# A change to a kernel

A Trainium2 kernel in raw Bass. Each change is traced through the code before it is run; then its result is given, and at the end why.

## The inputs

From the reference program:

~~~python
D_MODEL = 1024
BATCH = 1
SEQ = 512
DEPTH = 2
GRID_W = 64
CTX_LEN = 256
N_MIXERS = 4
RMS_EPS = 1e-6
D_FF = 4 * D_MODEL
GA_HEAD_DIM = 128
GA_N_HEADS = D_MODEL // GA_HEAD_DIM
GA_N_KV = 2
GA_GROUP = GA_N_HEADS // GA_N_KV
ROPE_THETA = 10000.0
Q_BLOCK = 128
HY_ORDER = 2
HY_SHORT = 3
HY_FILTER_HIDDEN = 64
HY_BANDS = 16
HY_EMB = 1 + 2 * HY_BANDS
HY_DECAY_SHORT = 0.3
HY_DECAY_LONG = 1.5
HY_TARGET = 1e-2
SSM_D_INNER = 2 * D_MODEL
SSM_HEAD_DIM = 64
SSM_N_HEADS = SSM_D_INNER // SSM_HEAD_DIM
SSM_GROUPS = 4
SSM_D_STATE = 128
SSM_CONV = 3
SSM_CHUNK = 128
SSM_GN = SSM_GROUPS * SSM_D_STATE
SSM_IN_DIM = 2 * SSM_D_INNER + 2 * SSM_GN + 2 * SSM_N_HEADS
NA_HEAD_DIM = 64
NA_N_HEADS = D_MODEL // NA_HEAD_DIM
NA_KH = 8
NA_KW = 16
kernel_name = 'hybrid_dit_interleaved_prefix_ctx'
~~~

The reference program's inputs, by name, type and shape:

~~~text
x: float32 [1, 512, 1024]
c: float32 [1, 1024]
ctx: float32 [1, 256, 1024]
c_ctx: float32 [1024]
ada_w: float32 [2, 1024, 6144]
ada_b: float32 [2, 6144]
norm_g: float32 [2, 4, 1024]
mlp_w1: float32 [2, 1024, 4096]
mlp_w2: float32 [2, 4096, 1024]
ga_w_in: float32 [1, 1024, 1536]
ga_q_gain: float32 [1, 128]
ga_k_gain: float32 [1, 128]
ga_w_out: float32 [1, 1024, 1024]
hy_w_in: float32 [1, 1024, 3072]
hy_conv_w: float32 [1, 3, 3072]
hy_conv_b: float32 [1, 3072]
hy_f_w1: float32 [1, 33, 64]
hy_f_b1: float32 [1, 64]
hy_f_w2: float32 [1, 64, 64]
hy_f_b2: float32 [1, 64]
hy_f_w3: float32 [1, 64, 4096]
hy_f_freq: float32 [1, 2, 64]
hy_skip: float32 [1, 2, 1024]
hy_w_out: float32 [1, 1024, 1024]
ssm_w_in: float32 [0, 1024, 5184]
ssm_conv_w: float32 [0, 3, 3072]
ssm_conv_b: float32 [0, 3072]
ssm_dt_bias: float32 [0, 2, 32]
ssm_a_log: float32 [0, 2, 32]
ssm_d: float32 [0, 32]
ssm_norm_g: float32 [0, 2048]
ssm_w_out: float32 [0, 2048, 1024]
na_w_in: float32 [0, 1024, 3072]
na_rpb: float32 [0, 16, 15, 31]
na_w_out: float32 [0, 1024, 1024]
~~~

## The kernel

This version passes the check below. Parts that the changes do not touch are left out, as marked.

~~~python
import math
from contextlib import ExitStack
import concourse.bass as bass
import concourse.mybir as mybir
import numpy as np
F32 = mybir.dt.float32
F32R = mybir.dt.float32r
ALU = mybir.AluOpType
ACT = mybir.ActivationFunctionType
AX = mybir.AxisListType
P = 128
D = 1024
KC = D // P
NT = 512
NC = 256
NK = NT + NC
KT = NK // P
HD = 128
NH = 8
NKV = 2
GROUP = NH // NKV
QT = NT // P
EPS = 1e-6
FH = 64
# ... lines 25 to 31 stand in the diff
U_QKV = 0
U_OUT0 = U_QKV + QKV_UNITS
U_MLP0 = U_OUT0 + OUT_UNITS
U_HY = U_MLP0 + MLP_UNITS
U_OUT1 = U_HY + HY_UNITS
U_MLP1 = U_OUT1 + OUT_UNITS
UNITS = U_MLP1 + MLP_UNITS
AHEAD = 3
ADA_START = [0, 16, 48, 96]
ADA_RING = 4
ADA_QUARTER = 48 // QUARTERS
# ... lines 43 to 45 left out
CE, CO, SE, SO, CEI, SEI = range(6)
TWO_PI_A = 6.28125
TWO_PI_B = float(np.float32(2 * math.pi - 6.28125))
TWO_PI_C = float(np.float32(2 * math.pi - 6.28125 - TWO_PI_B))
MAGIC = 12582912.0
def build(nc, xT, ctxT, cT, cols, wpack, apack, fw1, fw2, fw3, featsT, decay, tables, consts, ropes, fdram, out):
    with ExitStack() as ctx:
        def sb(name, shape, dt=F32, stack=ctx):
            return stack.enter_context(nc.sbuf_tensor(name, shape, dt))
        def sem(name):
            return ctx.enter_context(nc.semaphore(name))
        raw = sb("raw", [P, 2, D])
        with ExitStack() as area:
            afirst = sb("afirst", [P, 4, D], F32, area)
            crows = sb("crows", [P, 2, D], F32, area)
            cdiag = sb("cdiag", [P, 2, D], F32, area)
        whi = sb("whi", [P, 4, D], F32R)
        wlo = sb("wlo", [P, 4, D], F32R)
        araw = sb("araw", [P, 2, D])
        x = sb("x", [P, KC, NT])
        hhi = sb("hhi", [P, KC, NT], F32R)
        hlo = sb("hlo", [P, KC, NT], F32R)
        ghi = sb("ghi", [P, KC, NT], F32R)
        glo = sb("glo", [P, KC, NT], F32R)
        S = sb("scratch", [P, 12, NT])
# ... lines 71 to 83 left out
        ident, ones, rotm = (cst[:, n, :] for n in range(3))
        y = S[:, 0:KC, :]
        with ExitStack() as area:
            thi = sb("thi", [P, 6, NT], F32R, area)
            tlo = sb("tlo", [P, 6, NT], F32R, area)
            fs = sb("fs", [P, 12, NT], F32, area)
        with ExitStack() as area:
            khi = sb("khi", [P, NKV, NK], F32R, area)
            klo = sb("klo", [P, NKV, NK], F32R, area)
            vhi = sb("vhi", [P, KT, NKV, HD], F32R, area)
            vlo = sb("vlo", [P, KT, NKV, HD], F32R, area)
            phi = sb("phi", [P, 2, KT, 2 * P], F32R, area)
            plo = sb("plo", [P, 2, KT, 2 * P], F32R, area)
        with ExitStack() as area:
            sb("below", [P, 4 * NKV * NK], F32, area)
# ... lines 99 to 104 stand in the diff
            zhi = sb("zhi", [P, 4, NT], F32R, area)
            zlo = sb("zlo", [P, 4, NT], F32R, area)
            es = sb("es", [P, 4, NT], F32, area)
        with ExitStack() as area:
            sb("below2", [P, 12 * NT], F32, area)
            amore = sb("amore", [P, ADA_RING - 2, D], F32, area)
            crow1 = sb("crow1", [P, D], F32, area)
        AB = ctx.enter_context(nc.psum_tensor("bank01", [P, 2, NT], F32))
        B2 = ctx.enter_context(nc.psum_tensor("bank2", [P, NT], F32))
        B3 = ctx.enter_context(nc.psum_tensor("bank3", [P, NT], F32))
        SC = ctx.enter_context(nc.psum_tensor("bank45", [P, 2, NT], F32))
        SD = ctx.enter_context(nc.psum_tensor("bank67", [P, 2, NT], F32))
        SCD = (SC, SD)
# ... lines 118 to 123 left out
        rope_in = sem("rope_in")
        table2_in = sem("table2_in")
# ... lines 126 to 134 left out
        unit_done = sem("unit_done")
        evac_done = sem("evac_done")
# ... lines 137 to 145 left out
        asum_done = sem("asum_done")
# ... lines 147 to 151 left out
        thi_done = sem("thi_done")
        tlo_done = sem("tlo_done")
# ... lines 154 to 161 left out
        fout_done = sem("fout_done")
# ... lines 163 to 173 left out
        h_done = sem("h_done")
        vt_done = sem("vt_done")
        vhi_done = sem("vhi_done")
        vlo_done = sem("vlo_done")
# ... lines 178 to 186 left out
        job_lo = sem("job_lo")
# ... lines 188 to 222 left out
        block = ctx.enter_context(nc.Block())
        FPAIR = ((hhi, hlo), (ghi, glo))
        FE = (fs[:, 8, :], fs[:, 9, :])
# ... lines 226 to 238 stand in the diff
        XH = [S[:, 4 + j % 4, :] for j in range(KC)]
        YC = [y[:, j, :] for j in range(KC)]
        PROB = [S[:, 2 * n:2 * n + 2, :].rearrange("p a b -> p (a b)")[:, 0:NK] for n in range(2)]
        FP, FP_, FQ, FQ_ = (araw[:, n // 2, n % 2 * NT:(n % 2 + 1) * NT] for n in range(4))
        SPEC = (S[:, 10, :], es[:, 2, :], S[:, 11, :], S[:, 8, :])
        def jobs_of(t):
            return [(n, job) for n, job in enumerate(JOBS) if job[0] == t]
        NQ = NH * QT
# ... lines 247 to 252 left out
        def f(ap):
            return ap.bitcast(F32)
        crow = S[:, 6:8, :].rearrange("p a b -> p (a b)")
        def arow_slot(a, k):
            if a < ADA_START[1]:
                return afirst[:, k, :]
            if k < 2:
                return araw[:, k, :]
# ... lines 261 to 275 left out
        def _(sp):
# ... lines 277 to 283 left out
            sp.dma_start(S[:, 0:6, :], tables).then_inc(table_in, 16)
# ... lines 285 to 299 left out
            for q in range(5):
                for ft in range(2):
# ... lines 302 to 306 left out
                    if q == 0:
                        sp.dma_start(raw[:, ft, :], wpack[ft]).then_inc(raw_in[ft], 16)
                    else:
# ... lines 310 to 313 left out
                        sp.wait_ge(fout_done, 4 * m + 4)
                        sp.dma_start(fdram[m], S[:, 0:4, :]).then_inc(filt_out, 16)
            def load_unit(u, s):
                sp.wait_ge(hi_done, u - 1)
                sp.wait_ge(lo_done, u - 1)
                sp.dma_start(raw[:, s, :], wpack[u]).then_inc(raw_in[s], 16)
            def load_units(u0, u1):
                if u0 % 2:
                    load_unit(u0, 1)
                    u0 += 1
                with sp.Fori(0, (u1 - u0) // 2) as i:
                    for s in range(2):
                        load_unit(u0 + 2 * i + s, s)
                if u1 % 2:
                    load_unit(u1 - 1, 0)
            load_units(2, U_OUT0 + 5)
            sp.wait_ge(job_sin, len(ROPE))
            sp.wait_ge(job_cos, len(ROPE))
            sp.wait_ge(job_lo, len(JOBS))
            for a in range(16, 48):
                if a >= 16 + ADA_RING:
                    sp.wait_ge(asum_done, a - ADA_RING + 1)
                sp.dma_start(arow_slot(a, a % ADA_RING), apack[a]).then_inc(arow_in[a % ADA_RING], 16)
            load_units(U_OUT0 + 5, U_MLP0 + 5)
            sp.wait_ge(asum_done, 48)
# ... lines 339 to 348 left out
            with sp.Fori(0, QUARTERS - 1) as q:
# ... lines 350 to 354 left out
                sp.dma_start(out[j], x[:, j, :]).then_inc(x_out, 16)
            sp.wait_ge(filt_out, 8 * 16)
            sp.wait_ge(x_out, KC * 16)
# ... lines 358 to 363 stand in the diff
                if j:
                    own(ins)
                    ins = nc.gpsimd.tensor_tensor(S[:, 7, :], S[:, 7, :], S[:, 6, :], ALU.add)
# ... lines 367 to 370 left out
            for a in range(16):
                pool.wait_ge(arow_in[a % ADA_RING], 16 * (a // ADA_RING + 1))
                if a >= 2:
                    pool.wait_ge(asum_done, a - 1)
                nc.gpsimd.tensor_tensor(cdiag[:, a % 2, :], arow_slot(a, a % ADA_RING), crows[:, 1, :],
                                        ALU.mult).then_inc(amul_done, 1)
                if a == 7:
                    pool.wait_ge(x_in, 16)
# ... lines 379 to 385 stand in the diff
                if r >= 2:
                    pool.wait_ge(job_lo, ROPE[r - 2] + 1)
                nc.gpsimd.tensor_tensor(S[:, 10 + r % 2, :], S[:, 8 + n % 2, :], araw[:, 0, 0:NT],
                                        ALU.mult).then_inc(job_cos, 1)
            pool.wait_ge(crow_done, 5)
            for a in range(16, 48):
                pool.wait_ge(arow_in[a % ADA_RING], 16 * (a // ADA_RING + 1))
                slot = arow_slot(a, a % ADA_RING)
# ... lines 394 to 399 stand in the diff
                        pool.wait_ge(y_done, b // 2 * 32 + 24 + j + 1)
                    dst = S[:, 10 + (j == 0), :]
                    ins = nc.gpsimd.tensor_tensor(dst, y[:, j, :], y[:, j, :], ALU.mult)
# ... lines 403 to 408 left out
            pool.wait_ge(h_done, 3 * KC)
# ... lines 410 to 413 left out
            for k, (o, c) in enumerate(STAGES):
                for ft in range(2):
# ... lines 416 to 420 left out
                    pool.dma_start(araw[:, :, :].rearrange("p a (b n) -> p (a b) n", b=2),
                                   fdram[2 * (2 * c + o) + ft]).then_inc(filt_in, 16)
            y_squares(2)
            pool.wait_ge(h_done, 5 * KC)
# ... lines 425 to 428 left out
        def _(act):
            own = Own(act, own_act)
            A = nc.scalar.activation
            def prep(u, s, r):
                act.wait_ge(raw_in[r], (u - r) * 8 + 16)
                if not isinstance(u, int) or u >= 4:
                    act.wait_ge(unit_done, u - 3)
                A(whi[:, s, :], raw[:, r, :], ACT.Copy).then_inc(hi_done, 1)
# ... lines 437 to 452 left out
            for k in range(2):
                act.wait_ge(sin_arg, k + 1)
                A(S[0:FH, 7 + k, :], S[0:FH, 9, :], ACT.Sin).then_inc(sin_done, 1)
                if k == 0:
                    for v in range(2):
                        act.wait_ge(csum_done, 2 * v + 2)
                        A(crows[:, v, :], SCD[v][:, :, :].rearrange("p a b -> p (a b)"), ACT.Copy).then_inc(crow_done, 2)
                    act.wait_ge(table_in, 16)
                    A(thi[:, :, :], S[:, 0:6, :], ACT.Copy).then_inc(thi_done, 1)
            def filter_his(n):
# ... lines 463 to 470 left out
                A(hi[:, tt, :], FE[n % 2], ACT.Copy).then_inc(eo_hi, 1)
                act.wait_ge(gen_used, 2 * n + 2)
                A(hi[:, 4 + tt, :], FO[n % 2], ACT.Copy).then_inc(eo_hi, 1)
                act.wait_ge(amul_done, n + 1)
                A(cdiag[:, n % 2, :], cdiag[:, n % 2, :], ACT.Copy,
                  accum_out=mods[:, 1, n:n + 1]).then_inc(asum_done, 1)
            def filter_odds(m):
                act.wait_ge(fdft_done, m + 1)
                if m:
                    act.wait_ge(fout_done, 4 * m)
                A(S[:, 10, :], SC[:, 1, :], ACT.Copy).then_inc(fodd_done, 1)
                A(S[:, 11, :], SD[:, 1, :], ACT.Copy).then_inc(fodd_done, 1)
            for q in range(4):
                for ft in range(2):
                    filter_his(4 * q + 2 * ft)
                    filter_his(4 * q + 2 * ft + 1)
                    if q:
                        filter_odds(2 * (q - 1) + ft)
# ... lines 489 to 493 left out
            A(CSQ, ctxs[:, :, :], ACT.Square).then_inc(csq_done, 1)
            act.wait_ge(fdft_done, 6)
# ... lines 496 to 507 stand in the diff
                if t < QKV_UNITS:
                    prep(t + AHEAD, (t + AHEAD) % 4, (t + AHEAD) % 2)
                for n, (_, ps, w, r, key, hi, lo) in jobs_of(t - 2):
                    act.wait_ge(job_full, n + 1)
                    A(hi, S[:, 10 + r % 2, :] if r is not None else S[:, 8 + n % 2, 0:w], ACT.Copy).then_inc(job_hi, 1)
                for n, (_, ps, w, r, key, hi, lo) in jobs_of(t - 1):
                    act.wait_ge(job_ss, n + 1)
                    if n >= 2:
                        act.wait_ge(job_qn, n - 1)
# ... lines 517 to 524 stand in the diff
                    A(S[:, 4 + n % 2, 0:w], ps, ACT.Square).then_inc(job_sq, 1)
                    if n >= 4:
                        act.wait_ge(job_lo, n - 3)
                    ins = A(S[:, n % 4, 0:w], ps, ACT.Copy)
                    if i + 1 < len(jobs_of(t)):
# ... lines 530 to 538 stand in the diff
                    m = (n - 6) // 2
                    act.wait_ge(pv_done, m + 1)
                    A(hhi[:, m // 2, (m % 2) * 2 * P:(m % 2 + 1) * 2 * P], (B2, B3)[m % 2][:, 0:2 * P],
                      ACT.Copy).then_inc(ohi_done, 1)
                m = n - 3
                if 0 <= m < NQ:
# ... lines 545 to 547 left out
                    A(phi[:, m // 2 % 2, :, (m % 2) * P:(m % 2 + 1) * P].rearrange("p (a b) c -> p a b c", a=2),
                      AB[:, :, 0:3 * P].rearrange("p a (b c) -> p a b c", b=3), ACT.Copy).then_inc(phi_done, 1)
                m = n - 1
                if 0 <= m < NQ:
# ... lines 552 to 554 left out
                    A(PROB[m % 2], SCORE[m % 2], ACT.Exp, bias=nmax[:, m % 2:m % 2 + 1],
                      accum_out=rsum[:, m % 2:m % 2 + 1]).then_inc(exp_done, 1)
                if n == 1:
                    act.wait_ge(csum_done, 5)
                    A(crow, AB[:, :, :].rearrange("p a b -> p (a b)"), ACT.Copy).then_inc(crow_done, 1)
                a = n - 4
                if 0 <= a < 32:
                    act.wait_ge(amul_done, a + 17)
                    slot = arow_slot(16, a % ADA_RING)
                    A(slot, slot, ACT.Copy, accum_out=mods[:, 0, 16 + a:17 + a]).then_inc(asum_done, 1)
# ... lines 565 to 584 stand in the diff
                A(S[:, 8, :], B2[:, :], ACT.Sqrt, scale=1.0 / D, bias=epst[:, 0:1]).then_inc(sd_done, 1)
                if b == 3:
                    return
                square_sum(b, x, NT, lambda j: act.wait_ge(x_done, b * KC + j + 1))
                root(b, S[:, 9, :], NT)
                operand_hi(b + 2, hhi, BOUND[b][4], BOUND[b][5], 0, YC, range(KC))
            def quarter(l, q, last=False):
                u0 = (U_MLP0, U_MLP1)[l] + 16 * q
                c0 = l * 32 + 8 * q
                for j in range(8):
                    prep(u0 + j + AHEAD, (j + AHEAD) % 4, (j + AHEAD) % 2)
                    act.wait_ge(unit_done, u0 + j + 1)
# ... lines 597 to 602 left out
                    A(S[:, 8 + j % 2, :], AB[:, j % 2, :], ACT.Relu).then_inc(evac_done, 1)
                    act.wait_ge(evac_done, u0 + j + 1)
                    A(S[:, 10 + j % 2, :], S[:, 8 + j % 2, :], ACT.Square).then_inc(g_full, 1)
                    act.wait_ge(g_full, c0 + j + 1)
                    A(ghi[:, j, :], S[:, 10 + j % 2, :], ACT.Copy).then_inc(ghi_done, 1)
                for j in range(8):
                    u = u0 + 8 + j
                    if not last or u + AHEAD < UNITS:
                        prep(u + AHEAD, (j + AHEAD) % 4, (j + AHEAD) % 2)
                    act.wait_ge(unit_done, u + 1)
                    if j >= 2:
                        act.wait_ge(y_done, c0 + j - 1)
                    A(S[:, 8 + j % 2, :], AB[:, j % 2, :], ACT.Copy).then_inc(evac_done, 1)
            out_units(U_OUT0)
            boundary(0)
            quarter(0, 0)
            with act.Fori(1, QUARTERS) as q:
                quarter(0, q)
            boundary(1)
            def hy_unit(n):
                u = U_HY + n
                act.wait_ge(unit_done, u + 1)
# ... lines 625 to 627 left out
                own(A(centre, AB[:, n % 2, :], ACT.Identity, scale=col[:, C_CW + 24 + n:C_CW + 25 + n],
                      bias=col[:, C_CB + n:C_CB + n + 1]))
                A(es[:, 0, :], AB[:, n % 2, :], ACT.Copy).then_inc(evac_done, 1)
            def hy_prep(n):
                u = U_HY + n + AHEAD
                prep(u, u % 4, u % 2)
# ... lines 634 to 636 left out
            def z_hi(k):
                for tt in range(4):
                    act.wait_ge(zt_done, 4 * k + tt + 1)
                    A(zhi[:, tt, :], SCD[tt // 2][:, tt % 2, :], ACT.Copy).then_inc(zhi_done, 1)
            def skip(k):
                o, c = STAGES[k]
                for j in range(4 * c, 4 * c + 4):
                    A(y[:, j, :], y[:, j, :], ACT.Copy,
                      scale=col[:, C_SK + 8 * o + j:C_SK + 8 * o + j + 1]).then_inc(skip_done, 1)
            def odd_halves(m):
# ... lines 647 to 649 left out
                A(S[:, 9, :], SC[:, 1, :], ACT.Copy).then_inc(odd_done, 1)
                A(S[:, 10, :], SD[:, 1, :], ACT.Copy).then_inc(odd_done, 1)
            def spectrum_hi(m):
                if m % 2 == 0 and m:
                    act.wait_ge(inv_done, 2 * m)
                for e in range(4):
                    act.wait_ge(spec_full, 4 * m + e + 1)
                    A(ghi[:, 2 * e + m % 2, :], SPEC[e], ACT.Copy).then_inc(spec_hi, 1)
# ... lines 658 to 676 left out
            for j in range(KC):
                act.wait_ge(tap_done, 24 if j >= 4 else 20)
                act.wait_ge(unit_done, U_HY + 24)
                A(ghi[:, j, :], y[:, j, :], ACT.Copy).then_inc(z3_hi, 1)
# ... lines 681 to 688 left out
        def _(dve):
# ... lines 690 to 693 left out
            def prep(u, s, r):
                dve.wait_ge(hi_done, u + 1)
                TT(wlo[:, s, :], raw[:, r, :], f(whi[:, s, :]), ALU.subtract).then_inc(lo_done, 1)
# ... lines 697 to 700 left out
            def operand(k, src, buf, rs, gains, hi, lo, l, t, v, js):
                w = hi.shape[2]
                def lo_part(j):
                    dve.wait_ge(hhi_done, k * KC + j + 1)
                    STT(lo[:, j, :], buf[j], shift(l, t, j, v), f(hi[:, j, :]), ALU.add,
                        ALU.subtract).then_inc(h_done, 1)
                for j in js:
                    if k == 0 and j >= 4:
                        dve.wait_ge(h_done, j - 3)
# ... lines 710 to 714 left out
            def modulation(b):
# ... lines 716 to 718 left out
                if b == 0:
                    dve.wait_ge(asum_done, 16)
# ... lines 721 to 723 left out
                elif b == 1:
                    dve.wait_ge(asum_done, 48)
# ... lines 726 to 747 left out
            for v in range(2):
                for k in range(KC):
                    TS(cdiag[:, v, k * P:(k + 1) * P], ident, ce[:, k, v:v + 1], None, ALU.mult).then_inc(cdiag_done, 1)
# ... lines 751 to 770 left out
            dve.wait_ge(thi_done, 1)
            TT(tlo[:, :, :], S[:, 0:6, :], f(thi[:, :, :]), ALU.subtract).then_inc(tlo_done, 1)
            dve.wait_ge(tlo_done, 1)
# ... lines 774 to 793 left out
            def filter_los(n):
# ... lines 795 to 797 left out
                TT(lo[:, tt, :], FE[n % 2], f(hi[:, tt, :]), ALU.subtract).then_inc(eo_lo, 1)
                dve.wait_ge(eo_hi, 2 * n + 2)
                TT(lo[:, 4 + tt, :], FO[n % 2], f(hi[:, 4 + tt, :]), ALU.subtract).then_inc(eo_lo, 1)
            def filter_outs(m):
                dve.wait_ge(fodd_done, 2 * m + 2)
                if m:
                    dve.wait_ge(filt_out, 16 * m)
                TT(S[:, 0, :], SC[:, 0, :], S[:, 10, :], ALU.add).then_inc(fout_done, 1)
                TT(S[:, 1, :], SC[:, 0, :], S[:, 10, :], ALU.subtract).then_inc(fout_done, 1)
                TT(S[:, 2, :], SD[:, 0, :], S[:, 11, :], ALU.add).then_inc(fout_done, 1)
                TT(S[:, 3, :], S[:, 11, :], SD[:, 0, :], ALU.subtract).then_inc(fout_done, 1)
            for q in range(4):
                for ft in range(2):
# ... lines 811 to 817 left out
                    if q:
                        filter_outs(2 * (q - 1) + ft)
            modulation(0)
            inverse_root(0, S[:, 9, :], NT)
            latent = dict(k=0, src=x, buf=XH, rs=S[:, 9, :], gains=gain[:, 0, 0, :], hi=hhi, lo=hlo, l=0, t=0, v=0)
# ... lines 823 to 842 stand in the diff
                        dve.wait_ge(rope_in, 16)
                        dve.wait_ge(job_rot, r + 1)
                        dve.wait_ge(job_qn, n + 1)
                        TT(S[:, n % 4, :], B3[:, :], araw[:, 1, 0:NT], ALU.mult).then_inc(job_sin, 1)
# ... lines 847 to 855 left out
                    TT(lo, full, f(hi), ALU.subtract).then_inc(job_lo, 1)
                for n, (_, ps, w, r, key, hi, lo) in jobs_of(t - 1):
                    dve.wait_ge(job_sd, n + 1)
                    own(nc.vector.reciprocal(S[:, 6 + n % 2, 0:w], S[:, 6 + n % 2, 0:w]))
                    dve.wait_ge(evac_done, t)
                    if n >= 2:
                        dve.wait_ge(job_lo, n - 1)
                    g = col[:, C_KG:C_KG + 1] if key else qg[:, 0:1]
                    STT(S[:, 8 + n % 2, 0:w], S[:, n % 4, 0:w], g, S[:, 6 + n % 2, 0:w], ALU.mult,
                        ALU.mult).then_inc(job_qn, 1)
            for k in range(KC):
                TS(S[:, 4 + k // 4, k % 4 * P:(k % 4 + 1) * P], ident, ce[:, k, 0:1], None,
                   ALU.mult).then_inc(cdiag_done, 1)
            def o_lo(m):
                dve.wait_ge(ohi_done, m + 1)
                cols_ = slice((m % 2) * 2 * P, (m % 2 + 1) * 2 * P)
                TT(hlo[:, m // 2, cols_], (B2, B3)[m % 2][:, 0:2 * P], f(hhi[:, m // 2, cols_]), ALU.subtract).then_inc(olo_done, 1)
            for n in range(NQ + 5):
                m = n - 2
                if 0 <= m < NQ:
# ... lines 876 to 879 left out
                    TS(PROB[m % 2], PROB[m % 2], rinv[:, m % 2:m % 2 + 1], None, ALU.mult).then_inc(p_done, 1)
                m = n - 3
                if 0 <= m < NQ:
                    dve.wait_ge(phi_done, m + 1)
                    for half in range(2):
                        at = slice(3 * half, 3 * half + 3)
                        TT(plo[:, m // 2 % 2, at, (m % 2) * P:(m % 2 + 1) * P],
                           AB[:, half, 0:3 * P].rearrange("p (b c) -> p b c", b=3),
                           f(phi[:, m // 2 % 2, at, (m % 2) * P:(m % 2 + 1) * P]), ALU.subtract).then_inc(plo_done, 1)
                if n < NQ:
# ... lines 890 to 892 left out
                    nc.vector.tensor_reduce(out=nmax[:, n % 2:n % 2 + 1], in_=SCORE[n % 2], op=ALU.max,
                                            axis=AX.X, negate=True).then_inc(nmax_done, 1)
# ... lines 895 to 908 stand in the diff
                inverse_root(nb, S[:, 8, :], NT)
                for j in range(KC):
                    own(STT(y[:, j, :], y[:, j, :], gcol(lg, ng, j), S[:, 8, :], ALU.mult, ALU.mult))
# ... lines 912 to 916 left out
                operand(b + 2, x, YC, S[:, 9, :], gain[:, lo_, no_, :], hhi, hlo, ls, ts, 0, range(KC))
            def quarter(l, q, last=False):
                u0 = (U_MLP0, U_MLP1)[l] + 16 * q
# ... lines 920 to 926 left out
                for j in range(8):
                    prep(u0 + j + AHEAD, (j + AHEAD) % 4, (j + AHEAD) % 2)
                    dve.wait_ge(ghi_done, c0 + j + 1)
                    TT(glo[:, j, :], S[:, 10 + j % 2, :], f(ghi[:, j, :]), ALU.subtract).then_inc(g_done, 1)
                    modulate(j)
                for j in range(8):
                    u = u0 + 8 + j
                    if not last or u + AHEAD < UNITS:
                        prep(u + AHEAD, (j + AHEAD) % 4, (j + AHEAD) % 2)
                    dve.wait_ge(evac_done, u + 1)
# ... lines 937 to 942 left out
                if l == 0:
                    dve.wait_ge(asum1_done, ADA_QUARTER * (q + 1))
                    at = 48 + ADA_QUARTER * q
# ... lines 946 to 952 stand in the diff
            with dve.Fori(1, QUARTERS) as q:
                quarter(0, q)
            modulation(2)
            boundary(1)
            def hy_prep(n):
                u = U_HY + n + AHEAD
                prep(u, u % 4, u % 2)
            def hy_unit(n):
                dve.wait_ge(evac_done, U_HY + n + 1)
# ... lines 962 to 970 left out
            def spectrum_a(m):
# ... lines 972 to 976 left out
                own(TT(c_, SC[:, 0, :], c_, ALU.subtract))
                own(TT(s_, s, SD[:, 0, :], ALU.subtract))
# ... lines 979 to 983 left out
                own(TT(e2, e2, e3, ALU.subtract))
# ... lines 985 to 987 left out
            def spectrum_b(m):
# ... lines 989 to 991 left out
                own(TT(e3, e3, s, ALU.subtract))
# ... lines 993 to 998 left out
                TT(SPEC[1], e2, e3, ALU.subtract).then_inc(spec_full, 1)
                TT(SPEC[2], c, c_, ALU.add).then_inc(spec_full, 1)
                dve.wait_ge(spec_full, 4 * m + 3)
                TT(SPEC[3], c, c_, ALU.subtract).then_inc(spec_full, 1)
                for e in range(4):
                    dve.wait_ge(spec_hi, 4 * m + e + 1)
                    TT(glo[:, 2 * e + m % 2, :], SPEC[e], f(ghi[:, 2 * e + m % 2, :]),
                       ALU.subtract).then_inc(spec_lo, 1)
# ... lines 1007 to 1009 left out
            def z_los(k):
                for tt in range(4):
                    dve.wait_ge(zhi_done, 4 * k + tt + 1)
                    TT(zlo[:, tt, :], SCD[tt // 2][:, tt % 2, :], f(zhi[:, tt, :]), ALU.subtract).then_inc(zlo_done, 1)
# ... lines 1014 to 1035 left out
                    if k < 4 and s < 3:
                        (spectrum_b, spectrum_a, spectrum_b)[s](2 * k + (s + 1) // 2)
                    hy_unit(n + s)
# ... lines 1039 to 1045 stand in the diff
            quarter(1, QUARTERS - 1, last=True)
            boundary(3)
        @block.tensor
        def _(pe):
            mm = nc.tensor.matmul
            def mm3(o, lh, ll, rh, rl, first, last):
                mm(o, lh, rh, start=first, stop=False)
                mm(o, lh, rl, start=False, stop=False)
                return mm(o, ll, rh, start=False, stop=last)
            def unit_ready(u):
                pe.wait_ge(hi_done, u + 1)
                pe.wait_ge(lo_done, u + 1)
                if not isinstance(u, int) or u >= 2:
                    pe.wait_ge(evac_done, u - 1)
            def unit(u, s, o, hi, lo, chunk_ready=None):
                unit_ready(u)
                for k in range(KC):
                    if chunk_ready:
                        chunk_ready(k)
                    w = slice(k * P, (k + 1) * P)
                    ins = mm3(o, whi[:, s, w], wlo[:, s, w], hi[:, k, :], lo[:, k, :], k == 0, k == KC - 1)
                return ins
# ... lines 1068 to 1074 left out
            for v in range(2):
                pe.wait_ge(cdiag_done, KC * (v + 1))
                for half in range(2):
                    mm(SCD[v][:, half, :], ones, cdiag[:, v, half * NT:(half + 1) * NT], start=True,
# ... lines 1079 to 1093 left out
            def filter_dft(m):
# ... lines 1095 to 1097 left out
                pe.wait_ge(tlo_done, 1)
                if m:
                    pe.wait_ge(fout_done, 4 * m)
                else:
                    pe.wait_ge(crow_done, 4)
                for kind, bank in ((CE, SC[:, 0, :]), (CO, SC[:, 1, :]), (SE, SD[:, 0, :]), (SO, SD[:, 1, :])):
                    at = (4 if kind in (SE, SO) else 0) + (2 if kind in (CO, SO) else 0)
                    for kt in range(2):
                        w = slice(kt * 256 + ft * P, kt * 256 + (ft + 1) * P)
                        ins = mm3(bank, thi[:, kind, w], tlo[:, kind, w], hi[:, at + kt, :],
                                  lo[:, at + kt, :], kt == 0, kt == 1)
# ... lines 1109 to 1119 left out
            pe.wait_ge(csq_done, 1)
            pe.wait_ge(sd_done, 1)
            for j in range(KC):
# ... lines 1123 to 1149 stand in the diff
                        pe.wait_ge(job_qn, n + 1)
                        if r:
                            pe.wait_ge(job_sin, r)
                        mm(B3[:, :], rotm, S[:, 8 + n % 2, :], start=True, stop=True).then_inc(job_rot, 1)
                for n, (_, ps, w, r, key, hi, lo) in jobs_of(t - 1):
# ... lines 1155 to 1158 left out
            def prob_values(m):
# ... lines 1160 to 1163 left out
                for kt in range(KT):
                    ins = mm3((B2, B3)[m % 2][:, 0:2 * P], vhi[:, kt, g, :], vlo[:, kt, g, :],
                              phi[:, m % 2, kt, :], plo[:, m % 2, kt, :], kt == 0, kt == KT - 1)
                ins.then_inc(pv_done, 1)
            for n in range(NQ + 4):
                m = n - 3
                if 0 <= m < NQ:
# ... lines 1171 to 1175 left out
                    for kt in range(KT):
                        ins = nc.tensor.transpose(AB[:, kt // 3, kt % 3 * P:(kt % 3 + 1) * P],
                                                  PROB[m % 2][:, kt * P:(kt + 1) * P], ident)
                    ins.then_inc(pt_done, 1)
# ... lines 1180 to 1186 stand in the diff
                    mm3(SCD[n % 2][:, 0, :], ghi[:, h, w], glo[:, h, w], khi[:, g, 0:NT], klo[:, g, 0:NT], True, True)
                    mm3(SCD[n % 2][:, 1, 0:NC], ghi[:, h, w], glo[:, h, w], khi[:, g, NT:NK], klo[:, g, NT:NK],
# ... lines 1189 to 1194 stand in the diff
                    prob_values((n - 5) // 2)
            def boundary(b):
                nb = 2 * b + NORMS_BEFORE
# ... lines 1198 to 1204 left out
            def out_units(u0, hi, lo, ready):
                with pe.Fori(0, OUT_UNITS // 4) as i:
                    for s in range(4):
                        unit(u0 + 4 * i + s, s, AB[:, s % 2, :], hi, lo,
                             ready if s == 0 else None).then_inc(unit_done, 1)
            def quarter(l, q):
                u0 = (U_MLP0, U_MLP1)[l] + 16 * q
                c0 = l * 32 + 8 * q
                for j in range(8):
                    unit(u0 + j, j % 4, AB[:, j % 2, :], hhi, hlo,
                         (lambda k: pe.wait_ge(h_done, (2 + 2 * l) * KC + k + 1)) if j == 0 else None
                         ).then_inc(unit_done, 1)
                for j in range(8):
                    unit(u0 + 8 + j, j % 4, AB[:, j % 2, :], ghi, glo,
                         (lambda k: pe.wait_ge(g_done, c0 + k + 1)) if j == 0 else None).then_inc(unit_done, 1)
            pe.wait_ge(plo_done, 2 * NQ)
            out_units(U_OUT0, hhi, hlo, lambda k: pe.wait_ge(olo_done, NQ // 2))
            boundary(0)
            with pe.Fori(0, QUARTERS) as q:
                quarter(0, q)
            boundary(1)
            def hy_unit(n):
                u = U_HY + n
                unit(u, u % 4, AB[:, n % 2, :], hhi, hlo,
                     (lambda k: pe.wait_ge(h_done, 3 * KC + k + 1)) if n == 0 else None).then_inc(unit_done, 1)
            for n in range(4):
                hy_unit(n)
            def transposes(k):
# ... lines 1233 to 1235 left out
                for tt in range(4):
                    for i in range(4):
                        at = tt // 2 + 256 * (tt % 2)
                        ins = nc.tensor.transpose(SCD[tt // 2][:, tt % 2, i * P:(i + 1) * P],
                                                  y[:, 4 * STAGES[k][1] + i, at:at + 255:2], ident)
                    ins.then_inc(zt_done, 1)
            def forward(k, ft):
                if ft == 0:
                    pe.wait_ge(zlo_done, 4 * k + 4)
                    pe.wait_ge(tlo_done, 4)
                else:
                    pe.wait_ge(spec_free, 2 * k + 1)
                for kind, bank in ((CE, SC[:, 0, :]), (CO, SC[:, 1, :]), (SE, SD[:, 0, :]), (SO, SD[:, 1, :])):
                    at = 2 if kind in (CO, SO) else 0
                    for kt in range(2):
# ... lines 1251 to 1286 left out
            out_units(U_OUT1, ghi, glo, lambda k: pe.wait_ge(z3_lo, k + 1))
            boundary(2)
            with pe.Fori(0, QUARTERS) as q:
                quarter(1, q)
            boundary(3)
def even_first(n):
    return np.concatenate([np.arange(0, n, 2), np.arange(1, n, 2)])
def shape_tables():
    f32 = np.float32
    q = P // 4
    rot = np.zeros((P, P), f32)
# ... lines 1298 to 1300 left out
    consts = np.stack([np.eye(P, dtype=f32), np.ones((P, P), f32), rot], axis=1)
    t = np.arange(NT)
    nf = HD // 4
    inv = (f32(10000.0) ** (-np.arange(nf, dtype=f32) / f32(nf))).astype(f32)
    ar = (t // GRID_W).astype(f32)[None] * inv[:, None]
    ac = (t % GRID_W).astype(f32)[None] * inv[:, None]
    ang = np.concatenate([ar, ar, ac, ac], axis=0)
    ropes = np.stack([np.cos(ang), np.sin(ang)], axis=1).astype(f32)
    tl = np.linspace(0.0, 1.0, NT, dtype=f32)
    w = (f32(2.0 * math.pi) * np.arange(NT, dtype=f32) / f32(NT)).astype(f32)
    bands = np.linspace(1e-4, 15, 16, dtype=f32)
    bw = (bands[:, None] * w[None]).astype(f32)
    feats = np.concatenate([tl[None], np.cos(bw), -np.sin(bw)], axis=0).astype(f32)
    deltas = np.abs(np.linspace(math.log(1e-2) / 0.3, math.log(1e-2) / 1.5, D, dtype=f32))
    window = np.exp(-tl[:, None] * deltas[None]).astype(f32)
    order = even_first(NT)
    window = window[order].reshape(4, P, 2, NT).transpose(2, 0, 1, 3)
    k = np.arange(256)[None]
    m = np.arange(256)[:, None]
    even = np.pi * (2 * k + 1) * (2 * m) / 1024.0
    odd = np.pi * (2 * k + 1) * (2 * m + 1) / 1024.0
    kinds = [np.cos(even), np.cos(odd), np.sin(even), np.sin(odd), np.cos(even).T, np.sin(even).T]
    tables = np.stack([a.astype(f32).reshape(2, P, 256).transpose(1, 0, 2).reshape(P, 512) for a in kinds], axis=1)
    return consts, ropes, np.ascontiguousarray(feats[:, order]), np.ascontiguousarray(window), tables
def units_of(w):
    n = w.shape[1] // P
    return w.reshape(KC, P, n, P).transpose(2, 1, 0, 3).reshape(n, P, D)
def kernel(**inputs):
    import concourse.bacc as bacc
    from concourse.bass_utils import run_bass_kernel_spmd
    a = {k: np.asarray(v) for k, v in inputs.items()}
    f32 = np.float32
    def mlp_units(l):
        w1, w2 = a["mlp_w1"][l], a["mlp_w2"][l]
        parts = []
        for q in range(QUARTERS):
# ... lines 1337 to 1343 stand in the diff
        return v.reshape(-1, P).T
    cols = np.zeros((P, NCOLS), f32)
    cols[:, C_G:C_G + 64] = chunks(a["norm_g"])
# ... lines 1347 to 1355 left out
    consts, ropes, feats, window, tables = shape_tables()
    cT = np.stack([a["c"][0], a["c_ctx"]], axis=-1).reshape(KC, P, 2).transpose(1, 0, 2)
    arrays = {
        "xT": a["x"][0].T.reshape(KC, P, NT).transpose(1, 0, 2),
        "ctxT": a["ctx"][0].T.reshape(KC, P, NC).transpose(1, 0, 2),
        "cT": cT, "cols": cols, "wpack": wpack, "apack": apack,
        "fw1": a["hy_f_w1"][0], "fw2": a["hy_f_w2"][0], "fw3": a["hy_f_w3"][0].reshape(FH, 8, NT),
        "featsT": feats, "decay": window, "tables": tables, "consts": consts, "ropes": ropes,
    }
    arrays = {k: np.ascontiguousarray(v) for k, v in arrays.items()}
    nc = bacc.Bacc("TRN2", target_bir_lowering=False, num_devices=1)
    args = [nc.dram_tensor(f"in_{k}", v.shape, F32, kind="ExternalInput").ap() for k, v in arrays.items()]
    args.append(nc.dram_tensor("spectra", [8, P, 4, NT], F32, kind="Internal").ap())
    args.append(nc.dram_tensor("outT", [KC, P, NT], F32, kind="ExternalOutput").ap())
# ... lines 1370 to 1372 left out
    return np.ascontiguousarray(o.reshape(D, NT).T)[None]
~~~

## The check

Each version is built for the chip and then run in the instruction-level simulator with its race detector on. The run must end, and the outputs must be finite and agree with the reference within bounds. A version can fail by a data race, a semaphore race, a deadlock, NaN or inf, wrong values, a read of memory that it has not written, or a refusal by the build. The simulator fills memory that was never written with NaN and refuses most reads of bytes that still belong to an earlier tile.

## Change 1, to the kernel above

~~~diff
--- before.py
+++ after.py
@@ -25,7 +25,11 @@
 NFEAT = 33
 GRID_W = 64
 QUARTERS = 4
-QKV_UNITS = 12
+QKV_ORDER = (0, 1, 2, 3, 8, 9, 4, 5, 6, 7, 10, 11)
+QKV_UNITS = len(QKV_ORDER)
+UNIT_Q = [QKV_ORDER.index(h) for h in range(NH)]
+UNIT_K = [QKV_ORDER.index(NH + g) for g in range(NKV)]
+UNIT_V = [QKV_ORDER.index(NH + NKV + g) for g in range(NKV)]
 OUT_UNITS = 8
 MLP_UNITS = QUARTERS * 16
 HY_UNITS = 24
@@ -99,6 +103,9 @@
             chi = sb("chi", [P, KC, NC], F32R, area)
             clo = sb("clo", [P, KC, NC], F32R, area)
             ctxs = sb("ctxs", [P, KC, NC], F32, area)
+        with ExitStack() as area:
+            sb("below3", [P, 4 * NKV * NK + 2 * KC * NC], F32, area)
+            vt = sb("vt", [P, NKV, NK], F32, area)
         with ExitStack() as area:
             t2hi = sb("t2hi", [P, 6, NT], F32R, area)
             t2lo = sb("t2lo", [P, 6, NT], F32R, area)
@@ -226,13 +233,16 @@
         FO = (fs[:, 10, :], S[:, 4, :])
         DEC = (fs[:, 11, :], S[:, 9, :])
         GEN = (AB[:, 0, :], AB[:, 1, :], B2[:, :], B3[:, :])
-        JOBS = []
-        for g in range(NKV):
-            ps = SCD[g]
-            JOBS.append((2 + g, ps[:, 0, :], NT, g, True, khi[:, g, 0:NT], klo[:, g, 0:NT]))
-            JOBS.append((2 + g, ps[:, 1, 0:NC], NC, None, True, khi[:, g, NT:NK], klo[:, g, NT:NK]))
-        for h in range(NH):
-            JOBS.append((4 + h, AB[:, h % 2, :], NT, NKV + h, False, ghi[:, h, :], glo[:, h, :]))
+        JOBS, turn = [], 0
+        for u in range(QKV_UNITS):
+            if u in UNIT_Q:
+                h = UNIT_Q.index(u)
+                JOBS.append((u, AB[:, u % 2, :], NT, turn, False, ghi[:, h, :], glo[:, h, :]))
+            elif u in UNIT_K:
+                g = UNIT_K.index(u)
+                JOBS.append((u, SCD[g][:, 0, :], NT, turn, True, khi[:, g, 0:NT], klo[:, g, 0:NT]))
+                JOBS.append((u, SCD[g][:, 1, 0:NC], NC, None, True, khi[:, g, NT:NK], klo[:, g, NT:NK]))
+            turn += 1
         ROPE = [n for n, job in enumerate(JOBS) if job[3] is not None]
         SCORE = [b[:, :, :].rearrange("p a b -> p (a b)")[:, 0:NK] for b in SCD]
         CSQ = fs[:, 0:4, :].rearrange("p a (b n) -> p (a b) n", b=2)
@@ -358,6 +368,7 @@
         @block.gpsimd
         def _(pool):
             nc.gpsimd.memset(epst[:, :], EPS).then_inc(eps_set, 1)
+            pool.dma_start(araw[:, :, 0:NT], ropes).then_inc(rope_in, 16)
             def x_squares(j):
                 dst = S[:, 6 + (j == 0), :]
                 ins = nc.gpsimd.tensor_tensor(dst, x[:, j, :], x[:, j, :], ALU.mult)
@@ -379,7 +390,6 @@
                     pool.wait_ge(fmlp_done, 2)
                 if a >= 8:
                     x_squares(a - 8)
-            pool.dma_start(araw[:, :, 0:NT], ropes).then_inc(rope_in, 16)
             pool.wait_ge(rope_in, 16)
             for r, n in enumerate(ROPE):
                 pool.wait_ge(job_qn, n + 1)
@@ -394,6 +404,13 @@
                 nc.gpsimd.tensor_tensor(slot, slot, crow, ALU.mult).then_inc(amul_done, 1)
             def y_squares(b):
                 for j in range(KC):
+                    if b == 0 and j in (0, 2, 4):
+                        third = j // 2
+                        if third:
+                            pool.wait_ge(tlo_done, third + 1)
+                        else:
+                            pool.wait_ge(asum_done, 48)
+                        pool.dma_start(S[:, 8:10, :], tables[:, 2 * third:2 * third + 2, :]).then_inc(table2_in, 16)
                     if b % 2 == 0:
                         pool.wait_ge(evac_done, (U_OUT0, U_OUT1)[b // 2] + j + 1)
                     else:
@@ -496,12 +513,12 @@
             operand_hi(0, hhi, 0, 0, 0, XH, range(4))
             filter_odds(6)
             operand_hi(0, hhi, 0, 0, 0, XH, range(4, KC))
+            prep(0, 0, 0)
+            prep(1, 1, 1)
+            filter_odds(7)
             act.wait_ge(css_done, KC)
             A(S[:, 8, 0:NC], B2[:, 0:NC], ACT.Sqrt, scale=1.0 / D, bias=epst[:, 0:1]).then_inc(sd_done, 1)
             operand_hi(1, chi, 0, 0, 1, [ctxs[:, j, :] for j in range(KC)], range(KC))
-            filter_odds(7)
-            prep(0, 0, 0)
-            prep(1, 1, 1)
             act.wait_ge(filt_out, 8 * 16)
             prep(2, 2, 0)
             for t in range(QKV_UNITS + 2):
@@ -517,8 +534,9 @@
                     A(S[:, 6 + n % 2, 0:w], B2[:, 0:w], ACT.Sqrt, scale=1.0 / HD, bias=epst[:, 0:1]).then_inc(job_sd, 1)
                 if t < QKV_UNITS:
                     act.wait_ge(unit_done, t + 1)
-                if t < NKV:
-                    A(PROB[t], SCORE[t], ACT.Copy).then_inc(evac_done, 1)
+                if t in UNIT_V:
+                    g = UNIT_V.index(t)
+                    A(vt[:, g, :], SCORE[g], ACT.Copy).then_inc(evac_done, 1)
                 for i, (n, (_, ps, w, r, key, hi, lo)) in enumerate(jobs_of(t)):
                     if n >= 2:
                         act.wait_ge(job_ss, n - 1)
@@ -530,9 +548,10 @@
                         own(ins)
                     else:
                         ins.then_inc(evac_done, 1)
-                if 1 <= t <= NKV:
-                    act.wait_ge(vt_done, t)
-                    A(vhi[:, :, t - 1, :].rearrange("p (a b) c -> p a b c", a=2),
+                if t - 1 in UNIT_V:
+                    g = UNIT_V.index(t - 1)
+                    act.wait_ge(vt_done, g + 1)
+                    A(vhi[:, :, g, :].rearrange("p (a b) c -> p a b c", a=2),
                       AB[:, :, 0:3 * P].rearrange("p a (b c) -> p a b c", b=3), ACT.Copy).then_inc(vhi_done, 1)
             for n in range(NQ + 5):
                 if n >= 6 and n % 2 == 0:
@@ -565,20 +584,16 @@
             act.wait_ge(olo_done, NQ // 2)
             A(crow1[:, :], crow, ACT.Copy).then_inc(crow_done, 1)
             act.wait_ge(crow_done, 6)
-            act.wait_ge(asum_done, 48)
-            for third in range(3):
-                if third:
-                    act.wait_ge(tlo_done, third + 1)
-                act.dma_start(S[:, 8:10, :], tables[:, 2 * third:2 * third + 2, :]).then_inc(table2_in, 16)
-                act.wait_ge(table2_in, 16 * (third + 1))
-                A(t2hi[:, 2 * third:2 * third + 2, :], S[:, 8:10, :], ACT.Copy).then_inc(thi_done, 1)
             def out_units(u0):
-                with act.Fori(0, OUT_UNITS // 4) as i:
-                    for s in range(4):
-                        u = u0 + 4 * i + s
-                        prep(u + AHEAD, (s + AHEAD) % 4, (s + AHEAD) % 2)
-                        act.wait_ge(unit_done, u + 1)
-                        A(S[:, 4 * i + s, :], AB[:, s % 2, :], ACT.Copy).then_inc(evac_done, 1)
+                for j in range(OUT_UNITS):
+                    u = u0 + j
+                    prep(u + AHEAD, (j + AHEAD) % 4, (j + AHEAD) % 2)
+                    act.wait_ge(unit_done, u + 1)
+                    A(y[:, j, :], AB[:, j % 2, :], ACT.Copy).then_inc(evac_done, 1)
+                    if u0 == U_OUT0 and j in (1, 3, 5):
+                        third = j // 2
+                        act.wait_ge(table2_in, 16 * (third + 1))
+                        A(t2hi[:, 2 * third:2 * third + 2, :], S[:, 8:10, :], ACT.Copy).then_inc(thi_done, 1)
             def boundary(b):
                 nb = 2 * b + NORMS_BEFORE
                 act.wait_ge(yss_done, b + 1)
@@ -823,20 +838,21 @@
             operand(**latent, js=range(4))
             filter_outs(6)
             operand(**latent, js=range(4, KC))
+            prep(0, 0, 0)
+            prep(1, 1, 1)
+            filter_outs(7)
             inverse_root(1, S[:, 8, :], NC)
             operand(1, ctxs, [ctxs[:, j, :] for j in range(KC)], S[:, 8, :], gainc, chi, clo, 0, 0, 1, range(KC))
-            filter_outs(7)
-            prep(0, 0, 0)
-            prep(1, 1, 1)
             prep(2, 2, 0)
             for t in range(QKV_UNITS + 2):
                 if t < QKV_UNITS:
                     prep(t + AHEAD, (t + AHEAD) % 4, (t + AHEAD) % 2)
-                if 1 <= t <= NKV:
-                    dve.wait_ge(vhi_done, t)
+                if t - 1 in UNIT_V:
+                    g = UNIT_V.index(t - 1)
+                    dve.wait_ge(vhi_done, g + 1)
                     for half in range(2):
                         ps = AB[:, half, 0:3 * P].rearrange("p (a b) -> p a b", a=3)
-                        TT(vlo[:, 3 * half:3 * half + 3, t - 1, :], ps, f(vhi[:, 3 * half:3 * half + 3, t - 1, :]),
+                        TT(vlo[:, 3 * half:3 * half + 3, g, :], ps, f(vhi[:, 3 * half:3 * half + 3, g, :]),
                            ALU.subtract).then_inc(vlo_done, 1)
                 for n, (_, ps, w, r, key, hi, lo) in jobs_of(t - 2):
                     if r is not None:
@@ -895,14 +911,6 @@
                 if n >= 6 and n % 2 == 0:
                     o_lo((n - 6) // 2)
             modulation(1)
-            for third in range(3):
-                at = slice(2 * third, 2 * third + 2)
-                dve.wait_ge(thi_done, 2 + third)
-                TT(t2lo[:, at, :], S[:, 8:10, :], f(t2hi[:, at, :]), ALU.subtract).then_inc(tlo_done, 1)
-            def preps(u0, groups):
-                with dve.Fori(0, groups) as i:
-                    for s in range(4):
-                        prep(u0 + 4 * i + s + AHEAD, (s + AHEAD) % 4, (s + AHEAD) % 2)
             def boundary(b):
                 nb = 2 * b + NORMS_BEFORE
                 lg, ng, lo_, no_, ls, ts = BOUND[b]
@@ -946,7 +954,13 @@
                     TT(mods[:, 0, bass.ds(at, ADA_QUARTER)], asum[:, :],
                        col[:, bass.ds(C_AB + at, ADA_QUARTER)], ALU.add).then_inc(bias_done, 1)
                     dve.wait_ge(bias_done, q + 1)
-            preps(U_OUT0, OUT_UNITS // 4)
+            for j in range(OUT_UNITS):
+                prep(U_OUT0 + j + AHEAD, (j + AHEAD) % 4, (j + AHEAD) % 2)
+                if j in (1, 3, 5):
+                    third = j // 2
+                    at = slice(2 * third, 2 * third + 2)
+                    dve.wait_ge(thi_done, 2 + third)
+                    TT(t2lo[:, at, :], S[:, 8:10, :], f(t2hi[:, at, :]), ALU.subtract).then_inc(tlo_done, 1)
             boundary(0)
             dve.wait_ge(crow_done, 6)
             quarter(0, 0)
@@ -1039,7 +1053,9 @@
             for j in range(KC):
                 dve.wait_ge(z3_hi, j + 1)
                 TT(glo[:, j, :], y[:, j, :], f(ghi[:, j, :]), ALU.subtract).then_inc(z3_lo, 1)
-            preps(U_OUT1, OUT_UNITS // 4)
+            with dve.Fori(0, OUT_UNITS // 4) as i:
+                for s in range(4):
+                    prep(U_OUT1 + 4 * i + s + AHEAD, (s + AHEAD) % 4, (s + AHEAD) % 2)
             boundary(2)
             with dve.Fori(0, QUARTERS - 1) as q:
                 quarter(1, q)
@@ -1123,27 +1139,25 @@
                 mm(B2[:, 0:NC], ones, CSQ[:, j, :], start=j == 0, stop=j == KC - 1).then_inc(css_done, 1)
             filter_dft(7)
             for t in range(QKV_UNITS + 2):
-                if t < NKV:
-                    unit_ready(t)
-                    pe.wait_ge(fout_done, 32)
-                    unit(t, t % 4, SCD[t][:, 0, :], hhi, hlo, (lambda k: pe.wait_ge(h_done, k + 1)) if t == 0 else None)
-                    unit(t, t % 4, SCD[t][:, 1, 0:NC], chi, clo,
-                         (lambda k: pe.wait_ge(h_done, KC + k + 1)) if t == 0 else None).then_inc(unit_done, 1)
-                elif t < 2 * NKV:
-                    g = t - NKV
-                    unit(t, t % 4, SCD[g][:, 0, :], hhi, hlo)
-                    unit(t, t % 4, SCD[g][:, 1, 0:NC], chi, clo).then_inc(unit_done, 1)
+                if t in UNIT_Q:
+                    unit(t, t % 4, AB[:, t % 2, :], hhi, hlo,
+                         (lambda k: pe.wait_ge(h_done, k + 1)) if t == 0 else None).then_inc(unit_done, 1)
                 elif t < QKV_UNITS:
-                    if t == 2 * NKV:
-                        pe.wait_ge(vlo_done, 2 * NKV)
-                    unit(t, t % 4, AB[:, t % 2, :], hhi, hlo).then_inc(unit_done, 1)
-                if 1 <= t <= NKV:
+                    first = t == UNIT_K[0]
+                    if first:
+                        pe.wait_ge(fout_done, 32)
+                    ps = SCD[(UNIT_K if t in UNIT_K else UNIT_V).index(t)]
+                    unit(t, t % 4, ps[:, 0, :], hhi, hlo)
+                    unit(t, t % 4, ps[:, 1, 0:NC], chi, clo,
+                         (lambda k: pe.wait_ge(h_done, KC + k + 1)) if first else None).then_inc(unit_done, 1)
+                if t - 1 in UNIT_V:
+                    g = UNIT_V.index(t - 1)
                     pe.wait_ge(evac_done, t)
-                    if t > 1:
-                        pe.wait_ge(vlo_done, 2)
+                    if g:
+                        pe.wait_ge(vlo_done, 2 * g)
                     for kt in range(KT):
                         ins = nc.tensor.transpose(AB[:, kt // 3, kt % 3 * P:(kt % 3 + 1) * P],
-                                                  PROB[t - 1][:, kt * P:(kt + 1) * P], ident)
+                                                  vt[:, g, kt * P:(kt + 1) * P], ident)
                     ins.then_inc(vt_done, 1)
                 for n, (_, ps, w, r, key, hi, lo) in jobs_of(t - 2):
                     if r is not None:
@@ -1180,7 +1194,8 @@
                 if n < NQ:
                     h, qt = divmod(n, QT)
                     g = h // GROUP
-                    pe.wait_ge(job_lo, len(JOBS) - NH + h + 1)
+                    if n == 0:
+                        pe.wait_ge(job_lo, len(JOBS))
                     if n >= 2:
                         pe.wait_ge(exp_done, n - 1)
                     w = slice(qt * P, (qt + 1) * P)
@@ -1189,6 +1204,7 @@
                         True, True).then_inc(score_done, 1)
                 if n == 1:
                     pe.wait_ge(cdiag_done, 3 * KC)
+                    pe.wait_ge(vlo_done, 2 * NKV)
                     mm(AB[:, 0, :], ones, S[:, 4, :], start=True, stop=True)
                     mm(AB[:, 1, :], ones, S[:, 5, :], start=True, stop=True).then_inc(csum_done, 1)
                 if n >= 5 and n % 2 == 1:
@@ -1337,7 +1353,7 @@
             parts += [units_of(w1[:, q * D:(q + 1) * D]), units_of(w2[q * D:(q + 1) * D])]
         return parts
     win = units_of(a["ga_w_in"][0])
-    wpack = np.concatenate([win[10:12], win[8:10], win[0:8], units_of(a["ga_w_out"][0])] + mlp_units(0)
+    wpack = np.concatenate([win[list(QKV_ORDER)], units_of(a["ga_w_out"][0])] + mlp_units(0)
                            + [units_of(a["hy_w_in"][0]), units_of(a["hy_w_out"][0])] + mlp_units(1))
     apack = np.concatenate([a["ada_w"][l].T.reshape(48, P, D) for l in range(2)])
     def chunks(v):
~~~

### Trace

1. The diff, hunk by hunk.
 - Constants: `QKV_ORDER`, `UNIT_Q`, `UNIT_K`, `UNIT_V`. Q heads sit at units 0-3 and 6-9, K at 4, 5, V at 10, 11.
 - `vt` [P, 2, 768] is placed behind `below3`.
 - `JOBS` is rebuilt with `turn` as rope index.
 - Pool: the ropes DMA into `araw` moves to the start. `y_squares(0)` issues the three table DMAs into S[:, 8:10] (`table2_in`).
 - Act: `prep(0)`, `prep(1)` and `filter_odds(7)` move before the context operand. V goes to `vt`. vhi moves to the step after a V unit. t2hi moves into `out_units`, which is unrolled.
 - DVE: matching moves; vlo after a V unit; t2lo inside the U_OUT0 preps.
 - PE: unit dispatch by kind, transposes from `vt`, one `job_lo` wait of `len(JOBS)`, and a `vlo_done` wait at n == 1.
 - Host: `win[list(QKV_ORDER)]`.

2. Job numbering. Walking u: units 0-3 give jobs 0-3, unit 4 gives jobs 4, 5, unit 5 gives jobs 6, 7, and units 6-9 give jobs 8-11. `len(JOBS)` is 12, as before. The rope entries are jobs 0, 1, 2, 3, 4, 6, 8, 9, 10, 11. Their `turn` values are 0 to 9, equal to their index in `ROPE`, so `ROPE[r - 2]` and `job_sin, r` still count correctly. Host packing puts win[7] at unit 9 and win[10], win[11] at units 10, 11, matching the index lists.

3. Does `vt` overlay something live? `below3` is 4*1536 + 2*2048 = 10240 words, the sum of `below`, chi and clo, so `vt` starts where `ctxs` starts. `ctxs` is last read by the context operand. The write at t = 10 follows `unit_done` 11, and unit 4 waited for `h_done` up to 2*KC. `plo` also spans these bytes, but its first write waits `phi_done`. The phi copies read the probability transposes in AB, which PE issues after the V transposes, and MATMULs complete in program order according to the Trainium skill (TensorE). No conflict here.

4. Early units. Unit 0 now writes AB[:, 0] instead of SCD[0]. Its chunk wait is `h_done, k + 1`, reached after the DVE filter work in program order. SCD is first written at t = 4 behind `pe.wait_ge(fout_done, 32)`, and chi behind `h_done, KC + k + 1`. Both moved waits are present. `prep(0)` overwrites `afirst` bytes, but Act has already passed `amul_done, n + 1` with n = 15, so Pool's reads of them are finished.

5. Middle trip, t = 5, with the jobs of two K units in flight. Act for n = 7 waits `job_lo` 4, which is job 3, finished on DVE at t = 5 from PE's rotation at t = 5. PE gets there after unit 5, which needs `hi_done` 6, `lo_done` 6 and `evac_done` 4. Act's square root for n = 5 wants `job_qn` 4, made on DVE at t = 4. The chain moves.

6. V trips: who produces and who waits at t = 11? The three engines' orders are set side by side.
 PE at t = 11: unit 11, then since 10 is in `UNIT_V` with g = 0, `pe.wait_ge(evac_done, t)` = 11, met by Act's `A(vt[:, g, :], SCORE[g], ...)` at t = 10. The transposes raise `vt_done` to 1, then the rotation for job 11 (t - 2 = 9) follows, raising `job_rot`.
 Act at t = 11: no blocking V work comes first. It runs `for ... in jobs_of(t - 2): act.wait_ge(job_full, n + 1)`. jobs_of(9) holds job 11, so it waits `job_full` >= 12. Only at the bottom of the same trip come `act.wait_ge(vt_done, g + 1)` and the vhi copy with `.then_inc(vhi_done, 1)`.
 DVE at t = 11: after `prep(14, ...)`, the branch `if t - 1 in UNIT_V` holds, and `dve.wait_ge(vhi_done, g + 1)` waits for 1. Only after it comes `for ... in jobs_of(t - 2)`, which holds the rope work of job 11: `TT(S[:, n % 4, :], B3[:, :], araw[:, 1, 0:NT], ALU.mult).then_inc(job_sin, 1)` and the sum.

7. Question: can `job_full` reach 12 without that DVE loop? The line incrementing it is among lines 847 to 855, left out, inside this loop. The other engines are checked. Pool's rope loop is printed and makes only the cosine product and `job_cos`. PE makes only `job_rot`. Act itself waits. The value Act then copies, `S[:, 10 + r % 2, :]`, needs the sine product, which DVE makes in this trip after its vhi wait. So job 11's full value cannot precede DVE's passing of `vhi_done` 1.

8. Could `vhi_done` reach 1 from an earlier trip? The vhi copy is guarded by `t - 1 in UNIT_V`, first true at t = 11, and it stands behind the `job_full` loop on Act's in-order stream. So Act waits for DVE and DVE waits for Act. Was the cycle open before? V units were 0 and 1, vhi waits fell at t = 1 and 2, and jobs_of(t - 2) was empty there (the first jobs were unit 2). Moving V to 10, 11 puts job 11 of unit 9 into the same trip.

9. Does anything stop sooner? DVE at t = 10 takes jobs_of(8) with no V branch, since 9 is not in `UNIT_V`. Act at t = 10 finishes job 10's high part and the `vt` copy after `unit_done` 11. Pool's cosine for job 11 needs `job_qn` 12, made by DVE at t = 10, so the rope inputs are ready; DVE alone never gets to them. The stop is first reached at t = 11 on every schedule.

10. Remaining places, briefly. The table DMA of third 0 waits `asum_done` 48, after all scores. In the last third, DVE reads S[:, 8:10] after prep of unit 20 (j = 5). Act's boundary writes `S[:, 8, :]` after `yss_done`. Unit 19 needs only the low part made at j = 4, and the load of unit 22 needs `lo_done` 21, made by the prep just before that read. No printed line orders the read before the write, so it is a possible race, though lines 1198 to 1204 are left out. It lies far beyond t = 11. The ropes DMA now lands in `araw` early; for a < 16 `arow_slot` returns `afirst`, so the printed users leave it alone.

11. Weighing. The cycle at t = 11 (Act on `job_full` 12, DVE on `vhi_done` 1) is certain and comes first. The S[:, 8] overlap is only possible, later, and never reached. The forecast is a hang.

Verdict before the run: it deadlocks (chance of passing: 4 in 100).

### Result

The version deadlocked.

~~~text
DeadlockException: Deadlock detected!
simulate(): machine quiescent with 18 timeline(s) still parked — deadlock:
  core 0 I-1370: parked on SemWait { wait: SyncWait { sync_type: semaphore, id: 172, ant_name: Some("job_full"), wait_mode: sem_ge_imm, wait_value: Some(12), wait_reg: None }, receive_overhead_ns: 8 }
  core 0 I-174: parked on SemWait { wait: SyncWait { sync_type: semaphore, id: 171, ant_name: Some("job_sin"), wait_mode: sem_ge_imm, wait_value: Some(10), wait_reg: None }, receive_overhead_ns: 0 }
  core 0 I-3553: parked on SemWait { wait: SyncWait { sync_type: semaphore, id: 163, ant_name: Some("vhi_done"), wait_mode: sem_ge_imm, wait_value: Some(1), wait_reg: None }, receive_overhead_ns: 7 }
[cut]
~~~

## Trying a fix

Steps 6 to 8 found this fault: `job_full` 12 is Act at t = 11, `vhi_done` 1 is DVE, and `job_sin` 10 fits SP; the rest is cut. DVE must run its job loops before that wait. Step 10's unguarded `S[:, 8:10]` read needs a wait too.

~~~diff
--- before.py
+++ after.py
@@ -630,4 +630,5 @@
                     A(S[:, 8 + j % 2, :], AB[:, j % 2, :], ACT.Copy).then_inc(evac_done, 1)
             out_units(U_OUT0)
+            act.wait_ge(tlo_done, 4)
             boundary(0)
             quarter(0, 0)
@@ -848,11 +849,4 @@
                 if t < QKV_UNITS:
                     prep(t + AHEAD, (t + AHEAD) % 4, (t + AHEAD) % 2)
-                if t - 1 in UNIT_V:
-                    g = UNIT_V.index(t - 1)
-                    dve.wait_ge(vhi_done, g + 1)
-                    for half in range(2):
-                        ps = AB[:, half, 0:3 * P].rearrange("p (a b) -> p a b", a=3)
-                        TT(vlo[:, 3 * half:3 * half + 3, g, :], ps, f(vhi[:, 3 * half:3 * half + 3, g, :]),
-                           ALU.subtract).then_inc(vlo_done, 1)
                 for n, (_, ps, w, r, key, hi, lo) in jobs_of(t - 2):
                     if r is not None:
@@ -880,4 +874,11 @@
                     STT(S[:, 8 + n % 2, 0:w], S[:, n % 4, 0:w], g, S[:, 6 + n % 2, 0:w], ALU.mult,
                         ALU.mult).then_inc(job_qn, 1)
+                if t - 1 in UNIT_V:
+                    g = UNIT_V.index(t - 1)
+                    dve.wait_ge(vhi_done, g + 1)
+                    for half in range(2):
+                        ps = AB[:, half, 0:3 * P].rearrange("p (a b) -> p a b", a=3)
+                        TT(vlo[:, 3 * half:3 * half + 3, g, :], ps, f(vhi[:, 3 * half:3 * half + 3, g, :]),
+                           ALU.subtract).then_inc(vlo_done, 1)
             for k in range(KC):
                 TS(S[:, 4 + k // 4, k % 4 * P:(k % 4 + 1) * P], ident, ce[:, k, 0:1], None,
~~~

At t = 11 DVE now finishes job 11, which frees Act to copy vhi, and DVE subtracts vlo last. The second V transposes at t = 12 still wait for `vlo_done` 2. `tlo_done` reaches 4 (one early, three in the output units), needing only Act's j = 5 copy, so the new wait can end. The risk is a race hidden by the hang, in memory reused by the moved preps or the early ropes transfer, where left-out lines matter. Chance of passing: 73 in 100.

The patched version passed the check.

The run confirms that the cycle is gone and the numbers agree; the patched version was not run on a chip. The patch cures the fault. "DVE must run its job loops" is too strong: Act's vhi copy could instead move above its job loops. "needing only Act's j = 5 copy" leaves out DVE's third subtraction. No run tested `act.wait_ge(tlo_done, 4)` alone; its need rests on left-out lines.

## Why change 1 failed

Two engines may each wait for the other only if one of them makes what the other needs before its own wait. ScalarE and VectorE each take their own stream in order: the Trainium skill (PSUM) calls their queues strict FIFO. Before the change the V units came first, so in the trips with V waits the loops over `jobs_of(t - 2)` held no job.

A chip should hang too (not run), since the Trainium skill (The Big Picture) gives each engine its own instruction stream joined to the others only by semaphores.

The trace in hindsight. Steps 6 to 8 decided it. One sentence of step 4 is too broad: in VectorE's order `filter_outs(7)` comes after `h_done` has reached 8, so unit 0's chunk waits are not behind all of the filter work. That work reads SC and SD and not AB, and SCD is guarded by `fout_done` 32, so the conclusion stands. The recount of step 2 holds.

Step 7 rested partly on left-out lines, since the increment of `job_full` is not printed; the parked `job_full` wait supports the inference. Step 10's doubt, the unordered write of S[:, 8] at the boundary, is settled by neither run: the first stops earlier, and the patched version already has `act.wait_ge(tlo_done, 4)` before the square root. Whether left-out lines already ordered it is not shown.

To carry over. When a reordered schedule brings two kinds of work into the same loop trip, write out each engine's waits and increments for that trip in program order and look for a cycle of two or more engines in which each waits before making what the next one needs.
